# A change to a kernel

A Trainium2 kernel in raw Bass. Each change is traced through the code before it is run; then its result is given, and at the end why.

## The inputs

From the reference program:

~~~python
D_MODEL = 2048
BATCH = 1
SEQ = 256
DEPTH = 1
N_HEADS_MLA = 8
Q_LORA = 512
KV_LORA = 256
MLA_NOPE = 128
MLA_ROPE = 64
MLA_V = 128
MLA_QK = MLA_NOPE + MLA_ROPE
DIL_GROUPS = ((128, 1), (512, 4), (2048, 16))
N_DIL_GROUPS = len(DIL_GROUPS)
N_HEADS_DIL = 8
DIL_HEAD = 128
DIL_ROT = DIL_HEAD // 4
ROPE_THETA = 500000.0
D_FF = 5632
PLE_DIM = 256
EPS = 1e-6
Q_BLOCK = 128
NEG = -1e30
OFF_CQ = 0
OFF_CKV = OFF_CQ + Q_LORA
OFF_KR = OFF_CKV + KV_LORA
OFF_DIL = OFF_KR + MLA_ROPE
DIL_QKV = N_DIL_GROUPS * 3 * N_HEADS_DIL * DIL_HEAD
OFF_GATE = OFF_DIL + DIL_QKV
N_BRANCH = 2
D_IN = OFF_GATE + N_BRANCH * D_MODEL
kernel_name = "hybrid_mla_dilated_gated_macaron"
_drawn_inputs = setup_inputs
def setup_inputs(seed: int = 0) -> dict:
    key = jax.random.key(seed)
    ks = jax.random.split(key, 32)
    f32 = jnp.float32
    def nrm(k, shape, fan):
        return jax.random.normal(k, shape, f32) * fan ** -0.5
    def gain(k, shape):
        return 1.0 + 0.1 * jax.random.normal(k, shape, f32)
    Dp = DEPTH
    return {
        "x": jax.random.normal(ks[0], (BATCH, SEQ, D_MODEL), f32),
        "p": jax.random.normal(ks[1], (DEPTH, BATCH, SEQ, PLE_DIM), f32),
        "positions": jnp.arange(SEQ, dtype=jnp.int32)[None, :]
        + jax.random.randint(ks[2], (BATCH, 1), 0, 4096, dtype=jnp.int32),
        "g_ffn1": gain(ks[3], (Dp, D_MODEL)),
        "w1_gate": nrm(ks[4], (Dp, D_MODEL, D_FF), D_MODEL),
        "w1_up": nrm(ks[5], (Dp, D_MODEL, D_FF), D_MODEL),
        "w1_down": nrm(ks[6], (Dp, D_FF, D_MODEL), D_FF),
        "g_mix": gain(ks[7], (Dp, D_MODEL)),
        "w_in": nrm(ks[8], (Dp, D_MODEL, D_IN), D_MODEL),
        "g_cq": gain(ks[9], (Dp, Q_LORA)),
        "w_uq": nrm(ks[10], (Dp, Q_LORA, N_HEADS_MLA * MLA_QK), Q_LORA),
        "g_ckv": gain(ks[11], (Dp, KV_LORA)),
        "w_ukv": nrm(ks[12], (Dp, KV_LORA, N_HEADS_MLA * (MLA_NOPE + MLA_V)), KV_LORA),
        "g_q_mla": gain(ks[13], (Dp, MLA_QK)),
        "g_k_mla": gain(ks[14], (Dp, MLA_QK)),
        "g_q_dil": gain(ks[15], (Dp, N_DIL_GROUPS, DIL_HEAD)),
        "g_k_dil": gain(ks[16], (Dp, N_DIL_GROUPS, DIL_HEAD)),
        "w_br_mla": nrm(ks[17], (Dp, N_HEADS_MLA * MLA_V, D_MODEL), N_HEADS_MLA * MLA_V),
        "w_br_dil": nrm(ks[18], (Dp, N_HEADS_DIL * DIL_HEAD, D_MODEL), N_HEADS_DIL * DIL_HEAD),
        "w_o": nrm(ks[19], (Dp, D_MODEL, D_MODEL), D_MODEL),
        "g_ffn2": gain(ks[20], (Dp, D_MODEL)),
        "w2_gate": nrm(ks[21], (Dp, D_MODEL, D_FF), D_MODEL),
        "w2_up": nrm(ks[22], (Dp, D_MODEL, D_FF), D_MODEL),
        "w2_down": nrm(ks[23], (Dp, D_FF, D_MODEL), D_FF),
        "g_ple": gain(ks[24], (Dp, D_MODEL)),
        "w_ple_gate": nrm(ks[25], (Dp, D_MODEL, D_MODEL), D_MODEL),
        "w_ple_proj": nrm(ks[26], (Dp, PLE_DIM, D_MODEL), PLE_DIM),
    }
def setup_inputs(seed=0):
    import zlib
    import numpy as np
    out = dict(_drawn_inputs(seed))
    spreads = {}
    factors = {'g_cq': 6.361,
     'g_ckv': 4.235,
     'g_q_mla': 6.081,
     'g_k_mla': 6.695,
     'g_q_dil': 6.84,
     'g_k_dil': 7.211,
     'g_ple': 37.093,
     'g_ffn2': 3.411}
    for name, (base, spread) in spreads.items():
        noise = np.random.default_rng([zlib.crc32(name.encode()), seed]).standard_normal(out[name].shape)
        drawn = base * np.exp(spread * noise) if base else spread * noise
        out[name] = __import__('jax').numpy.asarray(drawn.astype(out[name].dtype))
    for name, factor in factors.items():
        out[name] = (out[name] * factor).astype(out[name].dtype)
    return out
~~~

## The kernel

This version passes the check below. Parts that the changes do not touch are left out, as marked.

~~~python
from contextlib import ExitStack
import concourse.bass as bass
from concourse import mybir
ALU = mybir.AluOpType
ACT = mybir.ActivationFunctionType
AX_X = mybir.AxisListType.X
F32 = mybir.dt.float32
F32R = mybir.dt.float32r
BF16 = mybir.dt.bfloat16
I32 = mybir.dt.int32
ds = bass.ds
P = 128
BANK = 512
SLOTS = 4
UNIT = 1024
EPS = 1e-6
PRIMED = 1
# ... lines 18 to 25 left out
        self.eng, self.sem, self.n, self.past = eng, sem, 0, 0
# ... lines 27 to 35 left out
def hybrid_layer(nc, out, x, p, positions, g_ffn1, w1_gate, w1_up, w1_down, g_mix, w_in, g_cq, w_uq,
# ... lines 37 to 39 left out
    _, S, D = x.shape
# ... lines 41 to 43 left out
    QK = g_q_mla.shape[1]
    GROUPS, HD = g_q_dil.shape[1:]
    NOPE = HD
    ROPE = QK - NOPE
    H = w_br_dil.shape[1] // HD
    ROT = HD // 4
    LAT = LQ + LKV + ROPE
    OFF_GATE = LAT + GROUPS * 3 * H * HD
    NF = inverse_frequencies.shape[1]
    T, KD, KF = S // P, D // P, FF // P
# ... lines 54 to 56 left out
    NG = LQ // P + LKV // P
    FFN_TURNS, FFN_BODY = FF // BANK, 2 * KD // 2
    MERGE_TURNS, MERGE_BODY = D // BANK, 2 * (KD // 2 + H // 2)
# ... lines 60 to 63 left out
    (U_GU1, U_DOWN1, U_LAT, U_V0, U_UQ, U_UKV, U_V1, U_QK, U_V2, U_MERGE, U_WO, U_GU2, U_DOWN2, U_PLE) = starts
    UNITS = sum(counts)
    DOWN_ORDER = (0, 1, 2, 11, 3, 4, 16, 5, 17, 6, 18, 7, 19, 8, 20, 9, 21, 10, 12, 13, 14, 15)
    DOWN_PAIRS = (11, 16, 17, 18, 19, 20, 21)
# ... lines 68 to 71 left out
    with ExitStack() as ctx:
        def sem(name):
            return ctx.enter_context(nc.semaphore(name))
        def sb(name, shape, dt=F32):
            return ctx.enter_context(nc.sbuf_tensor(name, shape, dt))
        ps = ctx.enter_context(nc.psum_tensor("ps", [P, 8, BANK], F32))
# ... lines 78 to 89 left out
        KB = 1024
# ... lines 91 to 93 left out
        def whole(name, where, shape, dt=F32):
            return nc.alloc_sbuf_tensor_at(name, shape, dt, offset=front + where)
        res = whole("res", 0, [P, T, D])
        hT = whole("hT", 16 * KB, [P, KD, 2, S], F32R)
        hTh, hTl = hT[:, :, 0, :], hT[:, :, 1, :]
# ... lines 99 to 101 left out
        def at(name, where, shape, dt=F32):
            size = 4
            for n in shape[1:]:
                size *= n
            assert where + size <= room, (name, where, size, room)
            return nc.alloc_sbuf_tensor_at(name, shape, dt, offset=base + where)
# ... lines 108 to 110 left out
        FH, FL = at("FH", 0, [P, 4, 3, P], F32R), at("FL", 6 * KB, [P, 4, 3, P], F32R)
        sums, ends = at("sums", 12 * KB, [P, 4, BANK]), at("ends", 20 * KB, [P, 4, BANK])
        TH, TL = at("TH", 28 * KB, [P, 4, BANK], F32R), at("TL", 36 * KB, [P, 4, BANK], F32R)
        whole_x, forms = at("whole_x", 28 * KB, [P, 3, 2, S]), at("forms", 36 * KB, [P, 4, 3, P])
# ... lines 115 to 117 left out
        for q in range(len(DOWN_PAIRS)):
            place, where = (at, 97 * KB) if q == 0 else (whole, 32 * KB + (q - 1) * 3 * KB) if q < 6 else (at, 92 * KB)
# ... lines 120 to 122 left out
        sg, gs = at("sg", 88 * KB, [P, T, BANK]), at("gs", 92 * KB, [P, T, BANK])
        junk = at("junk", 88 * KB, [P, UNIT])
        grow_1, grow_rest = at("grow_1", 16 * KB, [KD, P]), at("grow_rest", 17 * KB, [3 * KD + NG + 2, P])
        angle, turns, freq = (at(n, 96 * KB + 256 * j, [P, NF]) for j, n in enumerate(("angle", "turns", "freq")))
        pos_i, pos_f = at("pos_i", 96 * KB + 768, [P, T], I32), at("pos_f", 96 * KB + 800, [P, T])
        q_tok, kv_tok = at("q_tok", 0, [P, T, H * QK]), at("kv_tok", 16 * KB, [P, T, H * (NOPE + HD)])
        cTh, cTl = at("cTh", 32 * KB, [P, NG, S], F32R), at("cTl", 38 * KB, [P, NG, S], F32R)
        nT = at("nT", 32 * KB, [P, H, 2, S])
        rh = at("rh", 48 * KB, [P, T, 2, H, ROPE])
        rT = at("rT", 56 * KB, [P, 2, H // 2, S])
        sq = at("sq", 56 * KB, [P, H * QK])
        tmpA, tmpB = at("tmpA", 62 * KB, [P, H, ROPE // 2]), at("tmpB", 63 * KB, [P, H, ROPE // 2])
        k_rot = at("k_rot", 96 * KB, [P, T, ROPE])
        c_tok = at("c_tok", 88 * KB, [P, T, LAT])
        prob_m, pT_m = at("prob_m", 88 * KB, [P, 2, 2 * P]), at("pT_m", 90 * KB, [P, 2 * P])
        om = at("om", 0, [P, H, 2, S], F32R)
        omh, oml = om[:, :, 0, :], om[:, :, 1, :]
        qT, kT = at("qT", 16 * KB, [P, H, GROUPS, S]), at("kT", 40 * KB, [P, H, GROUPS, S])
        vd = at("vd", 64 * KB, [P, GROUPS, T * UNIT])
        tok = at("tok", 88 * KB, [P, T, UNIT])
        ropeA, ropeB = (at(n, 96 * KB + 512 * j, [P, H, ROT // 2]) for j, n in enumerate(("ropeA", "ropeB")))
        prob_d, pT_d = at("prob_d", 88 * KB, [P, 2, 6 * P]), at("pT_d", 94 * KB, [P, 6 * P])
        sg_first = at("sg_first", 97 * KB, [P, T, BANK])
        od = at("od", 16 * KB, [P, H, 2, S], F32R)
# ... lines 147 to 152 stand in the diff
        raw_in = [sem(f"raw_in{j}") for j in range(SLOTS)]
        hi_ready, lo_ready = sem("hi_ready"), sem("lo_ready")
        unit_done = sem("unit_done")
        x_first, x_in = sem("x_first"), [sem(f"x_in{j}") for j in range(4)]
        ident_in, row1_in, rows_in, consts_in, gains_in, p_in = (
            sem(n) for n in ("ident_in", "row1_in", "rows_in", "consts_in", "gains_in", "p_in"))
        ones_ready, gains_turned, gcol_ready, angles_ready, tables_ready = (
            sem(n) for n in ("ones_ready", "gains_turned", "gcol_ready", "angles_ready", "tables_ready"))
        ss_ready, var_ready, dev_ready, inv_ready = (sem(n) for n in ("ss_ready", "var_ready", "dev_ready", "inv_ready"))
        turned, tr_hi, tr_lo = sem("turned"), sem("tr_hi"), sem("tr_lo")
        sig_ready, am_ready, a_turned, a_raw, ah_ready, a_ready = (
            sem(n) for n in ("sig_ready", "am_ready", "a_turned", "a_raw", "ah_ready", "a_ready"))
        forms_raw, forms_hi, forms_ready, sums_ready, TH_ready, TL_ready, fast_done, p1_out, g1_free, ends_ready, ups_out, a_forms_raw, a_forms_hi, a_forms_ready, g1_out = (
            sem(n) for n in ("forms_raw", "forms_hi", "forms_ready", "sums_ready", "TH_ready", "TL_ready", "fast_done",
                             "p1_out", "g1_free", "ends_ready", "ups_out", "a_forms_raw", "a_forms_hi", "a_forms_ready", "g1_out"))
        res_ready = sem("res_ready")
        lat_tok, lat_ss, lat_var, lat_dev, lat_ready = (
            sem(n) for n in ("lat_tok", "lat_ss", "lat_var", "lat_dev", "lat_ready"))
        uq_tok, ukv_tok, uq_tok_1, ukv_tok_1 = (sem(n) for n in ("uq_tok", "ukv_tok", "uq_tok_1", "ukv_tok_1"))
        mla_sq, mla_var, mla_dev, mla_inv, mla_scaled, q_rotated, mla_ready, mla_turned, rT_q, rT_k, nT_even, nT_odd = (
            sem(n) for n in ("mla_sq", "mla_var", "mla_dev", "mla_inv", "mla_scaled", "q_rotated", "mla_ready",
                             "mla_turned", "rT_q", "rT_k", "nT_even", "nT_odd"))
        dil_tok, dil_sq, dil_ss, dil_var, dil_dev, dil_ready, dil_turned, dil_T, dil_v = (
            sem(n) for n in ("dil_tok", "dil_sq", "dil_ss", "dil_var", "dil_dev", "dil_ready", "dil_turned",
                             "dil_T", "dil_v"))
        score_done, masked, exp_done, prob_ready, prob_turned, pT_ready, pv_done, o_hi, o_lo = (
            sem(n) for n in ("score_done", "masked", "exp_done", "prob_ready", "prob_turned", "pT_ready",
# ... lines 180 to 185 stand in the diff
        dve_step = sem("dve_step")
        ssq = small[:, 0:4]
        var, dev, inv, nwt = (small[:, 4 + 2 * j:6 + 2 * j] for j in range(4))
        css, cvar, cdev, cinv, cnwt = (small[:, 12 + 4 * j:16 + 4 * j] for j in range(5))
        mss, mvar, mdev, minv, mnwt = (small[:, 32 + 32 * j:64 + 32 * j] for j in range(5))
        dss, dvar, ddev, dinv, dnwt = (small[:, 32 + 32 * j:48 + 32 * j] for j in range(5))
        s_max, s_bias, s_sum, s_inv = (small[:, 192 + 16 * j:208 + 16 * j] for j in range(4))
        kss_m = small[:, 10:12]
        FAST_TURNS, FAST_PAIRS = range(1, FFN_TURNS - 1), (1, 3, 5)
        def fast(n):
# ... lines 196 to 204 stand in the diff
            return K == KF and i < K and DOWN_ORDER[i // 2] in DOWN_PAIRS
        def fasts_down(r, half, i):
            return (r // 2) * FASTS + TURN_FASTS + half * len(DOWN_PAIRS) + DOWN_PAIRS.index(DOWN_ORDER[i // 2])
        def down_forms(r, c):
            return [(r // 2 * len(DOWN_PAIRS) + q, q, p) for q, p in enumerate(DOWN_PAIRS) if p // 2 == c]
        CHUNK_HIGHS = (4, 5, 6, 8, 9, 10, 12, 13)
        def left_blocks(K, k):
            if K == KF:
# ... lines 213 to 217 left out
        LAST = [(0, 0, BANK, 4), (0, BANK, UNIT, 5), (1, 0, BANK, 6), (1, BANK, BANK + S, 7), (1, BANK + S, UNIT, 0)]
# ... lines 219 to 222 left out
        def _(sp):
            def wide(n, j, w, k, c0, width=UNIT, waits=1):
                sp.wait_ge(lo_ready, n + waits - SLOTS)
                sp.dma_start(raw[:, j % SLOTS, 0:width], w[0, k * P:(k + 1) * P, ds(c0, width)])\
                  .then_inc(raw_in[j % SLOTS], 16)
            def square(n, j, w, k, c0, waits=1):
                if waits and not (isinstance(n, int) and n < SLOTS):
                    sp.wait_ge(lo_ready, n + waits - SLOTS)
                sp.dma_start(raw[:, j % SLOTS, :].rearrange("p (k c) -> p k c", k=2),
                             w[0, k * P:(k + 2) * P, ds(c0, BANK)].rearrange("(k p) c -> p k c", p=P))\
                  .then_inc(raw_in[j % SLOTS], 16)
            def load_x(quarter, c0=0, c1=BANK):
                landed = x_first if c1 == S else x_in[quarter]
                c0, c1 = quarter * BANK + c0, quarter * BANK + c1
                sp.dma_start(res[:, :, c0:c1], x[0, :, c0:c1].rearrange("(t p) c -> p t c", p=P))\
                  .then_inc(landed, 16)
            def load_gains():
                r0 = 0
                for g in (g_mix, g_ffn2, g_ple, g_cq, g_ckv, g_q_mla[:, 0:NOPE], g_k_mla[:, 0:NOPE]):
                    n = g.shape[1] // P
                    sp.dma_start(grow_rest[r0:r0 + n, :], g[0].rearrange("(k p) -> k p", p=P)).then_inc(rows_in, 16)
                    r0 += n
            def load_tables():
                sp.dma_start(freq[:, :], inverse_frequencies[0].partition_broadcast(P)).then_inc(consts_in, 16)
                with nc.allow_non_contiguous_dma(reason="256 positions"):
                    sp.dma_start(pos_i[:, :], positions[0].rearrange("(t p) -> p t", p=P)).then_inc(consts_in, 16)
                for dst, src in ((gq_mla, g_q_mla[0]), (gk_mla, g_k_mla[0])):
                    sp.dma_start(dst[:, :], src.partition_broadcast(P)).then_inc(gains_in, 16)
                for dst, src in ((gq_dil, g_q_dil[0]), (gk_dil, g_k_dil[0])):
                    sp.dma_start(dst[:, :, :], src.partition_broadcast(P)).then_inc(gains_in, 16)
# ... lines 253 to 269 left out
            def down(u0, w):
                for half in range(2):
                    for i in range(KF):
                        n, k, c0 = u0 + half * KF + i, place_in(KF, i), half * UNIT
                        waits = 2 if i % 2 == 0 and i >= SLOTS and fast_down(KF, i - SLOTS) else 1
                        if fast_down(KF, i):
                            square(n, i, w, k // 2 * 2, c0 + i % 2 * BANK, waits)
                        else:
                            wide(n, i, w, k, c0, UNIT, waits)
# ... lines 279 to 282 left out
            load_x(0, 0, S)
            gate_up(U_GU1, w1_gate, w1_up, 0)
            down(U_DOWN1, w1_down)
            for k in range(KD):
                wide(U_LAT + k, k, w_in, k, 0, LAT)
# ... lines 288 to 294 left out
            projection(U_V1, V_COLS + 3 * UNIT)
            projection(U_QK, Q_COLS)
            with sp.Fori(0, GROUPS - 1) as g:
                projection(U_QK + KD + g * (2 * KD), K_COLS + g * (3 * UNIT))
                projection(U_QK + 2 * KD + g * (2 * KD), Q_COLS + 3 * UNIT + g * (3 * UNIT))
            projection(U_QK + (2 * GROUPS - 1) * KD, K_COLS + (GROUPS - 1) * 3 * UNIT)
            projection(U_V2, V_COLS + (GROUPS - 1) * 3 * UNIT)
            j = 0
            for w, c0, K in ((w_in, OFF_GATE, KD), (w_in, OFF_GATE + D, KD), (w_br_mla, 0, H), (w_br_dil, 0, H)):
# ... lines 304 to 316 stand in the diff
            gate_up(U_GU2, w2_gate, w2_up, 1)
            down(U_DOWN2, w2_down)
            j = 0
            for h in range(2):
                for k in range(KD):
                    wide(U_PLE + j, j, w_ple_gate, k, h * UNIT)
                    j += 1
                for k in range(PLE // P):
                    wide(U_PLE + j, j, w_ple_proj, k, h * UNIT)
                    j += 1
            for t in range(T):
                sp.wait_ge(res_ready, PRIMED + 12 + t + 1)
                sp.dma_start(out[0, t * P:(t + 1) * P, 0:UNIT], res[:, t, 0:UNIT]).then_inc(out_done, 16)
            for n, (t, c0, c1, b) in enumerate(LAST):
                sp.wait_ge(out_ready, n + 1)
                sp.dma_start(out[0, t * P:(t + 1) * P, UNIT + c0:UNIT + c1], res[:, t, UNIT + c0:UNIT + c1])\
                  .then_inc(out_done, 16)
            sp.wait_ge(out_done, (T + len(LAST)) * 16)
        @block.gpsimd
        def _(pool):
            for s in (a_ready, res_ready, dil_turned, dil_T, dil_ready, m_ready, mprod_ready):
                pool.sem_inc(s, PRIMED)
            pool.memset(ones[:, :], 1.0).then_inc(ones_ready, 1)
        @block.tensor
        def _(pe):
# ... lines 342 to 349 left out
            def wide_unit(n, j, k, hi, lo, b0, width, K):
# ... lines 351 to 353 left out
                mm.then_inc(unit_done, 1)
            def square_unit(n, j, k, hi, lo, b0, K):
                pe.wait_ge(lo_ready, n + 1)
                s = j % SLOTS
                for t in range(T):
                    for kk in range(2):
                        xh, xl = (a[:, k + kk, t * P:(t + 1) * P] for a in (hi, lo))
                        c = slice(kk * BANK, (kk + 1) * BANK)
                        first, last = k + kk == 0, k + kk == K - 1
                        pe.matmul(ps[:, b0 + t, :], xh, wh[:, s, c], start=first, stop=False)
                        pe.matmul(ps[:, b0 + t, :], xh, wl[:, s, c], start=False, stop=False)
                        mm = pe.matmul(ps[:, b0 + t, :], xl, wh[:, s, c], start=False, stop=last)
                mm.then_inc(unit_done, 1)
            def turn_blocks(src, b0, done):
                for c in range(BANK // P):
                    for t in range(T):
                        c0 = (c % 2) * S + t * P
# ... lines 371 to 421 left out
            def fast_turn(u0, f, m):
                u, b0, b1 = u0 + m * FFN_BODY, free_bank(m), free_bank(m + 1)
# ... lines 424 to 427 left out
                for p in range(KD // 2):
# ... lines 429 to 438 left out
                    if p in FAST_PAIRS:
                        q = FAST_PAIRS.index(p)
                        forms = [(FH[:, a, q, :], FL[:, a, q, :]) for a in range(4)]
# ... lines 442 to 446 left out
            def fast_pair(n, j, p, hi, lo, forms, sum_hi, sum_lo, first, last, b0, c12, c21, b1, count):
                s, s1, ka, kb = j % SLOTS, (j + 1) % SLOTS, 2 * p, 2 * p + 1
                def product(bank, x, w, start, stop):
                    (xh, xl), (yh, yl) = x, w
                    pe.matmul(ps[:, bank, :], xh, yh, start=start, stop=False)
                    pe.matmul(ps[:, bank, :], xh, yl, start=False, stop=False)
                    return pe.matmul(ps[:, bank, :], xl, yh, start=False, stop=stop)
                def block(k, t):
                    return hi[:, k, t * P:(t + 1) * P], lo[:, k, t * P:(t + 1) * P]
                def weights(slot, c):
                    return wh[:, slot, c * BANK:(c + 1) * BANK], wl[:, slot, c * BANK:(c + 1) * BANK]
                S1, S3, S2, S4 = forms
                T1, T3, T2, T4 = ((sum_hi[:, a, :], sum_lo[:, a, :]) for a in range(4))
                pe.wait_ge(lo_ready, n + 1)
                product(b0, block(kb, 0), weights(s, 1), False, False)
                product(b1, block(ka, 0), weights(s, 0), first, last).then_inc(unit_done, 1)
                pe.wait_ge(lo_ready, n + 2)
                product(c12, S4, weights(s1, 1), False, False).then_inc(unit_done, 1)
                pe.wait_ge(TL_ready, 2 * count + 1)
                product(b1 + 2, S3, T3, first, last)
                product(b1 + 3, S1, T1, first, last)
                pe.wait_ge(TL_ready, 2 * count + 2)
                product(b1 + 1, S2, T2, first, last)
                product(c21, block(kb, 1), T4, False, False).then_inc(fast_done, 1)
# ... lines 471 to 582 left out
            def turn_heads(heads):
                for h in heads:
                    b, c0 = 4 + h % 4, h * (NOPE + HD)
# ... lines 586 to 597 left out
            for k in range(KD):
                if k == 10:
# ... lines 600 to 602 left out
                    for a in range(2):
                        for h2 in range(H // 2):
                            for t in range(T):
                                c0 = (h2 % 2) * S + t * P
# ... lines 607 to 624 left out
            def mla_values(h, t, m):
                c0 = h * (NOPE + HD) + NOPE
# ... lines 627 to 633 left out
            def qk_pass(s, a, u0, at_last=None):
                for k in range(KD):
                    if k == KD - 1 and at_last:
                        at_last()
                    if k == 11:
                        pe.wait_ge(dil_ready, PRIMED + 2 * s)
                        for h in range(H):
                            for t in range(T):
                                c0 = (4 - 4 * a) * BANK + h * S + t * P
# ... lines 643 to 646 left out
            with pe.Fori(0, GROUPS - 1) as g:
                pe.wait_ge(dil_T, PRIMED + 4 * g)
                qk_pass(2 * g + 1, 1, U_QK + KD + g * (2 * KD))
                pe.wait_ge(dil_T, PRIMED + 4 * g + 2)
                qk_pass(2 * g + 2, 0, U_QK + 2 * KD + g * (2 * KD))
            last = 2 * GROUPS - 1
            pe.wait_ge(dil_T, PRIMED + 2 * last - 2)
# ... lines 654 to 661 left out
            def first_scores():
                pe.wait_ge(dil_T, PRIMED + 4 * GROUPS)
                score(len(items), 0, dil_scores, 4)
            pe.wait_ge(dil_T, PRIMED + 2 * last)
            qk_pass(last + 1, 0, U_V2, first_scores)
            def first_gates(u):
# ... lines 668 to 670 left out
                    pe.wait_ge(gate_out, 1)
                square_unit(U_MERGE + u, u, 2 * (u % (KD // 2)), hTh, hTl, 2, KD)
            attention(len(items), dil_scores, dil_values, GROUPS, prob_d, pT_d, 4, 6, 0, first_gates)
            j = KD
            pe.wait_ge(masked, 2 * len(items))
            pe.wait_ge(pT_ready, 2 * len(items))
            for part, (hi, lo) in enumerate(((omh, oml), (odh, odl))):
                if part:
                    pe.wait_ge(o_lo, 2 * len(items))
# ... lines 680 to 705 stand in the diff
            down(U_DOWN2, aTh, aTl, KF, 3, a_ready, FFN_TURNS, lambda: last_a(1))
            j = 0
            for h in range(2):
                if h:
                    pe.wait_ge(psig_ready, 2)
                for k in range(KD):
                    if h == 0:
                        entry(3, k)
                        if k % 2 == 0:
                            pe.wait_ge(tr_lo, 2 * PAIRS[3] + k + 2)
                        if k == 10:
                            pe.wait_ge(p_in, 16)
                            pe.wait_ge(tr_lo, 2 * PAIRS[3] + KD)
                            for t in range(T):
                                for c in range(PLE // P):
                                    mm = pe.transpose(ps[:, 5, c * S + t * P:c * S + (t + 1) * P],
                                                      p_tok[:, t, c * P:(c + 1) * P], ident[:, :])
                            mm.then_inc(p_turned, 1)
                    wide_unit(U_PLE + j, j, k, hTh, hTl, 0, UNIT, KD)
# ... lines 725 to 745 left out
        def _(act):
# ... lines 747 to 757 left out
            def ahead(n, j):
                split(n + SLOTS, j)
# ... lines 760 to 762 left out
            def high(dst, g0, before, pairs, b0):
                for n, p in enumerate(pairs):
                    act.wait_ge(turned, before + p + 1)
                    for s in range(2):
                        k = 2 * p + s
                        act.activation(dst[:, k, :], ps[:, b0 + n, s * S:(s + 1) * S], ACT.Copy,
                                       scale=gcol[:, g0 + k:g0 + k + 1]).then_inc(tr_hi, 1)
# ... lines 770 to 792 left out
            def gate_up(u0, f):
                for n in range(FFN_TURNS * FFN_BODY):
                    m, v = divmod(n, FFN_BODY)
                    target = n + SLOTS
# ... lines 797 to 830 left out
            def half_split(n, j):
                s = j % SLOTS
                act.wait_ge(raw_in[s], 16 * (n // SLOTS + 1))
                act.wait_ge(unit_done, n - (SLOTS - 1))
                act.activation(wh[:, s, BANK:UNIT], raw[:, s, BANK:UNIT], ACT.Copy).then_inc(hi_ready, 1)
            def sums_high(count, src, dst):
                for a in range(2):
                    act.wait_ge(sums_ready, 2 * count + a + 1)
                    if count and a == 0:
                        act.wait_ge(fast_done, count)
                    act.activation(dst[:, 2 * a:2 * a + 2, :], src[:, 2 * a:2 * a + 2, :], ACT.Copy).then_inc(TH_ready, 1)
# ... lines 842 to 861 left out
            def turned_high(n, i, ready, dst, done):
                act.wait_ge(ready, n + 1)
                act.activation(dst[:, ds(i * 4, 4), :].rearrange("p k s -> p (k s)"), banks(6, UNIT), ACT.Copy)\
                   .then_inc(done, 1)
# ... lines 866 to 950 left out
            for t in range(T):
                for a, (c0, c1) in enumerate(((0, LQ), (LQ, LQ + LKV), (LQ + LKV, LAT))):
                    total = css[:, 2 * t + a:2 * t + a + 1] if a < 2 else kss_m[:, t:t + 1]
                    src = flat[:, 2 * t * BANK + c0:2 * t * BANK + c1]
# ... lines 955 to 973 left out
            for k in range(KD):
# ... lines 975 to 984 left out
                if k in (3, 4, 5, 6):
# ... lines 986 to 988 left out
                    for h in range(H):
                        c = (a * T + t) * H + h
                        src, step = ((q_tok, QK), (kv_tok, NOPE + HD))[a]
                        v = src[:, t, h * step:h * step + NOPE]
                        last = act.activation(v, v, ACT.Copy, scale=minv[:, c:c + 1])
# ... lines 994 to 998 left out
                if k in (11, 13):
                    for h in range((k - 11) * 2, (k - 11) * 2 + 4, 2):
                        act.wait_ge(mla_turned, 2 + h + 1)
                        for a in range(2):
                            ins = act.activation(nT[:, h, a, :], ps[:, 4 + h % 4, a * S:(a + 1) * S], ACT.Copy,
                                                 scale=gcol[:, 4 * KD + NG + a:4 * KD + NG + a + 1])
# ... lines 1005 to 1016 left out
            def follow(s, a, g, k):
                if k == 2:
                    root(dvar, ddev, dil_var, s + 1, dil_dev)
                if k == 11:
                    act.wait_ge(dil_turned, PRIMED + s + 1)
# ... lines 1022 to 1036 left out
            last = 2 * GROUPS - 1
# ... lines 1038 to 1041 left out
            for k in range(KD):
# ... lines 1043 to 1046 left out
                follow(last, 1, GROUPS - 1, k)
                if k == KD - 2:
                    exp(len(items), 0, prob_d, GROUPS, SCALE_DIL)
            def first_gates(u):
                ahead(U_MERGE + u, u)
                if u == KD // 2 - 1:
                    act.wait_ge(unit_done, U_MERGE + KD // 2)
                    for t in range(T):
                        last = act.activation(sg_first[:, t, :], ps[:, 2 + t, :], ACT.Copy, scale=inv[:, t:t + 1])
                    last.then_inc(gate_out, 1)
            attention(len(items), prob_d, pT_d, odh, GROUPS, SCALE_DIL, 6, 0, first_gates)
            def gate(b0, units, products):
                act.wait_ge(unit_done, units)
                act.wait_ge(mprod_ready, products)
                for t in range(T):
                    last = act.activation(sg[:, t, :], ps[:, b0 + t, :], ACT.Sigmoid, scale=inv[:, t:t + 1])
                last.then_inc(msig_ready, 1)
            act.wait_ge(gate_out, 1)
            act.activation(sg_first[:, :, :], sg_first[:, :, :], ACT.Sigmoid).then_inc(msig_ready, 1)
            for j in range(KD, MERGE_BODY):
                ahead(U_MERGE + j, j)
# ... lines 1068 to 1083 stand in the diff
            act.wait_ge(unit_done, U_PLE)
            act.dma_start(p_tok[:, :, :], p[0, 0].rearrange("(t p) c -> p t c", p=P)).then_inc(p_in, 16)
            j = 0
            for h in range(2):
                for k in range(KD + PLE // P):
                    if U_PLE + j + SLOTS < UNITS:
                        ahead(U_PLE + j, j)
                    if h == 0:
                        entry(3, k)
                    if h == 0 and k == 10:
                        act.wait_ge(p_turned, 1)
                        act.activation(pTh[:, :, :], ps[:, 5, :].rearrange("p (k s) -> p k s", s=S), ACT.Copy).then_inc(p_hi, 1)
                    if k == KD - 1:
                        act.wait_ge(unit_done, U_PLE + j + 1)
                        if h == 0:
                            act.wait_ge(inv_ready, 4)
                        for t in range(T):
                            if h:
                                act.wait_ge(res_ready, PRIMED + 12 + t + 1)
                            act.activation(sgp[:, t, :], banks(2 * t, UNIT), ACT.Sigmoid, scale=inv[:, t:t + 1])\
# ... lines 1104 to 1106 left out
        def _(dve):
            chain = Chain(dve, dve_step)
            def split(n, j):
                dve.wait_ge(hi_ready, n + 1)
                dve.tensor_tensor(wl[:, j % SLOTS, :], raw[:, j % SLOTS, :], wh[:, j % SLOTS, :].bitcast(F32),
                                  ALU.subtract).then_inc(lo_ready, 1)
            def ahead(n, j):
                split(n + SLOTS, j)
# ... lines 1115 to 1120 left out
            def rest(dst, hi, g0, before, pairs, b0):
                for n, p in enumerate(pairs):
                    dve.wait_ge(tr_hi, 2 * (before + p) + 2)
                    for s in range(2):
                        k = 2 * p + s
                        dve.scalar_tensor_tensor(out=dst[:, k, :], in0=ps[:, b0 + n, s * S:(s + 1) * S],
                                                 scalar=gcol[:, g0 + k:g0 + k + 1], in1=hi[:, k, :].bitcast(F32),
                                                 op0=ALU.mult, op1=ALU.subtract).then_inc(tr_lo, 1)
# ... lines 1129 to 1138 left out
            def gate_up(u0, f):
                for n in range(FFN_TURNS * FFN_BODY):
                    m, v = divmod(n, FFN_BODY)
                    target = n + SLOTS
# ... lines 1143 to 1168 left out
            def make_forms(f, step):
                hi, lo = (hT[:, 0:3 * KD // 4, a, :].rearrange("p (q k) s -> p q k s", k=4)[:, :, 2:4, :].bitcast(F32)
                          for a in range(2))
                A11, A12 = (whole_x[:, :, k, 0:P] for k in range(2))
                A21, A22 = (whole_x[:, :, k, P:S] for k in range(2))
                S1, S3, S2, S4 = (forms[:, a, :, :] for a in range(4))
# ... lines 1175 to 1187 left out
            def half_split(n, j):
                s = j % SLOTS
                dve.wait_ge(hi_ready, n + 1)
                dve.tensor_tensor(wl[:, s, BANK:UNIT], raw[:, s, BANK:UNIT], wh[:, s, BANK:UNIT].bitcast(F32),
                                  ALU.subtract).then_inc(lo_ready, 1)
            def sums_of(n, s, count, dst, free, halves):
                if count:
                    dve.wait_ge(free, halves * count)
                dve.wait_ge(raw_in[s + 1], 16 * (n // SLOTS + 1))
                B11_B12 = raw[:, s:s + 2, 0:BANK]
                B12_B22 = raw[:, s + 1, :].rearrange("p (a c) -> p a c", a=2)
                dve.tensor_tensor(dst[:, 0:2, :], B12_B22, B11_B12, ALU.subtract).then_inc(sums_ready, 1)
                dve.wait_ge(sums_ready, 2 * count + 1)
                chain(dve.tensor_tensor(dst[:, 2, :], raw[:, s + 1, BANK:UNIT], dst[:, 0, :], ALU.subtract))
                dve.tensor_tensor(dst[:, 3, :], raw[:, s, BANK:UNIT], dst[:, 2, :], ALU.subtract).then_inc(sums_ready, 1)
            def sums_rest(count, src, hi, dst):
                for a in range(2):
                    dve.wait_ge(TH_ready, 2 * count + a + 1)
                    dve.tensor_tensor(dst[:, 2 * a:2 * a + 2, :], src[:, 2 * a:2 * a + 2, :],
                                      hi[:, 2 * a:2 * a + 2, :].bitcast(F32), ALU.subtract).then_inc(TL_ready, 1)
            def first_ends(f, m):
# ... lines 1209 to 1211 left out
                both = ends[:, 3, :].unsqueeze(1).to_broadcast([P, 2, BANK])
                chain(dve.tensor_tensor(ends[:, 1:3, :], ps[:, b1 + 2:b1 + 4, :], both, ALU.add))
                dve.tensor_tensor(ends[:, 3, :], ps[:, b1 + 3, :], ends[:, 1, :], ALU.add).then_inc(g1_free, 1)
            def turn_ends(units, m):
                dve.wait_ge(unit_done, units)
                b0 = free_bank(m)
# ... lines 1218 to 1231 left out
            def chunk_forms(f, i):
                for count, q, p in down_forms(2 * f + 1, i):
# ... lines 1234 to 1236 left out
                    A11, A21, A12, A22 = (aR[:, 2 * p + k, t * P:(t + 1) * P] for k in range(2) for t in range(T))
                    S1, S3, S2 = (forms_d[q][:, a, :] for a in range(3))
# ... lines 1239 to 1271 left out
            def turned_rest(n, i, ready, dst, hi, done):
                dve.wait_ge(ready, n + 1)
                block = (dst[:, ds(i * 4, 4), :], hi[:, ds(i * 4, 4), :])
                lo, hi = (b.rearrange("p k s -> p (k s)") for b in block)
                dve.tensor_tensor(lo, banks(6, UNIT), hi.bitcast(F32), ALU.subtract).then_inc(done, 1)
# ... lines 1277 to 1468 left out
            def follow(s, a, g, k):
# ... lines 1470 to 1479 left out
                for t in range(T):
# ... lines 1481 to 1487 left out
                    if k == 4 + 2 * t:
# ... lines 1489 to 1491 left out
                        dve.wait_ge(dil_ready, PRIMED + 2 * s + t)
# ... lines 1493 to 1506 left out
            last = 2 * GROUPS - 1
            for k in range(KD):
                ahead(U_QK + last * KD + k, k)
                follow(last - 1, 0, GROUPS - 1, k)
            for k in range(KD):
                if k == KD - 1:
                    v_tile(GROUPS - 1, 0)
                if k < KD - 1:
                    ahead(U_V2 + k, k)
                follow(last, 1, GROUPS - 1, k)
# ... lines 1517 to 1519 left out
            attention(len(items), prob_d, dil_mask, odl, odh, GROUPS, SCALE_DIL, 4, 0,
                      lambda u: ahead(U_MERGE + u, u))
            def product(n, b0, src, dst, units):
                dve.wait_ge(msig_ready, n)
                dve.wait_ge(unit_done, units)
                both = "p t c -> p (t c)"
                dve.tensor_tensor(dst[:, :, :].rearrange(both), banks(b0, UNIT), src[:, :, :].rearrange(both), ALU.mult)\
                   .then_inc(mprod_ready, 1)
# ... lines 1528 to 1554 stand in the diff
            j = 0
            for h in range(2):
                for k in range(KD + PLE // P):
                    if U_PLE + j + SLOTS < UNITS:
                        ahead(U_PLE + j, j)
                    if h == 0:
                        entry(3, k)
                    if h == 0 and k == 10:
                        dve.wait_ge(p_hi, 1)
                        dve.tensor_tensor(pTl[:, :, :], ps[:, 5, :].rearrange("p (k s) -> p k s", s=S),
                                          pTh[:, :, :].bitcast(F32), ALU.subtract).then_inc(p_lo, 1)
                    j += 1
                if h == 0:
                    dve.wait_ge(unit_done, U_PLE + j)
                    for t in range(T):
                        dve.wait_ge(psig_ready, t + 1)
                        part, dst = sgp[:, t, :], res[:, t, 0:UNIT]
                        dve.tensor_tensor(part, part, banks(4 + 2 * t, UNIT), ALU.mult).then_inc(psig_used, 1)
                        dve.wait_ge(psig_used, t + 1)
                        dve.tensor_tensor(dst, dst, part, ALU.add).then_inc(res_ready, 1)
            for n, (t, c0, c1, b) in enumerate(LAST):
                dve.wait_ge(last_done, n + 1)
                dve.wait_ge(psig_ready, T + t + 1)
                part, dst = sgp[:, t, c0:c1], res[:, t, UNIT + c0:UNIT + c1]
# ... lines 1579 to 1581 left out
                dve.tensor_tensor(dst, dst, part, ALU.add).then_inc(out_ready, 1)
# ... lines 1583 to 1586 left out
    P, NEG, THETA = 128, -1e30, 500000.0
# ... lines 1588 to 1616 left out
~~~

## The check

Each version is built for the chip and then run in the instruction-level simulator with its race detector on. The run must end, and the outputs must be finite and agree with the reference within bounds. A version can fail by a data race, a semaphore race, a deadlock, NaN or inf, wrong values, a read of memory that it has not written, or a refusal by the build. The simulator fills memory that was never written with NaN and refuses most reads of bytes that still belong to an earlier tile. The race detector takes semaphore waits and drains, with what follows from them, as order. Queue order serves between TensorE's matmuls and transposes, except in the row-tile case below; on another engine it does not order a compute instruction's write after an earlier compute instruction's read, whatever the distance. It also counts as data races, when nothing orders them, two engines on one PSUM bank and 32-partition quadrant, reads included; two matmuls from different row tiles of one tiling mode into one bank and quadrant; and two Pool instructions in which different Q7 cores both read or both write the same 16 partitions, the cores being counted from each operand's start partition. A wait on an engine's compute instruction covers its earlier compute instructions. Most reads of SBUF or PSUM bytes last written under another tensor's name are refused, padding included.

## Change 1, to the kernel above

~~~diff
--- before.py
+++ after.py
@@ -147,6 +147,12 @@
         odh, odl = od[:, :, 0, :], od[:, :, 1, :]
         mTh, mTl = at("mTh", 48 * KB, [P, KD, S], F32R), at("mTl", 64 * KB, [P, KD, S], F32R)
         am = at("am", 80 * KB, [P, T, BANK])
+        ends_m = at("ends_m", 84 * KB, [P, 4, BANK])
+        TH_m, TL_m = at("TH_m", 32 * KB, [P, 4, BANK], F32R), at("TL_m", 40 * KB, [P, 4, BANK], F32R)
+        sums_m = at("sums_m", 40 * KB, [P, 4, BANK])
+        whole_m, forms_m = at("whole_m", 32 * KB, [P, 3, 2, S]), at("forms_m", 40 * KB, [P, 4, 3, P])
+        FH_m = at("FH_m", 96 * KB, [P, 4, 3, P], F32R)
+        FL_m = [at(f"FL_m{a}", where * KB, [P, 2, 3, P], F32R) for a, where in enumerate((60, 76))]
         sgp = at("sgp", 0, [P, T, UNIT])
         p_tok = at("p_tok", 16 * KB, [P, T, PLE])
         pTh, pTl = at("pTh", 18 * KB, [P, PLE // P, S], F32R), at("pTl", 20 * KB, [P, PLE // P, S], F32R)
@@ -180,6 +186,8 @@
                              "pv_done", "o_hi", "o_lo"))
         gate_out, msig_ready, mprod_ready, m_sum, m_turned, mh_ready, m_ready = (
             sem(n) for n in ("gate_out", "msig_ready", "mprod_ready", "m_sum", "m_turned", "mh_ready", "m_ready"))
+        m_forms_raw, m_forms_hi, m_forms_ready, m_p1_out, m_g1_free, m_ends = (
+            sem(n) for n in ("m_forms_raw", "m_forms_hi", "m_forms_ready", "m_p1_out", "m_g1_free", "m_ends"))
         p_turned, p_hi, p_lo, psig_ready, psig_used, last_done, last_used, out_ready, out_done = (
             sem(n) for n in ("p_turned", "p_hi", "p_lo", "psig_ready", "psig_used", "last_done", "last_used",
                              "out_ready", "out_done"))
@@ -196,9 +204,17 @@
             m, v = divmod(n, FFN_BODY)
             return n < FFN_TURNS * FFN_BODY and m in FAST_TURNS and v // 2 in FAST_PAIRS
         TURN_FASTS = len(FAST_TURNS) * len(FAST_PAIRS)
-        FASTS = TURN_FASTS + 2 * len(DOWN_PAIRS)
+        FFN_FASTS = TURN_FASTS + 2 * len(DOWN_PAIRS)
+        MERGE_PAIRS, GATES = (2, 4, 6), 2 * (KD // 2)
+        FASTS = FFN_FASTS + (MERGE_TURNS - 1) * len(MERGE_PAIRS)
         def fasts(f, m, index=0):
             return f * FASTS + (m - 1) * len(FAST_PAIRS) + index
+        def fast_merge(n):
+            i, v = divmod(n - U_MERGE, MERGE_BODY)
+            return 1 <= i < MERGE_TURNS and v < GATES and v // 2 in MERGE_PAIRS
+        def fasts_merge(n):
+            i, v = divmod(n - U_MERGE, MERGE_BODY)
+            return FFN_FASTS + (i - 1) * len(MERGE_PAIRS) + MERGE_PAIRS.index(v // 2)
         def place_in(K, i):
             return 2 * DOWN_ORDER[i // 2] + i % 2 if K == KF else i
         def fast_down(K, i):
@@ -304,13 +320,15 @@
                 for k in range(0, K, 2):
                     square(U_MERGE + j, j, w, k, c0)
                     j += 1
-            with sp.Fori(1, MERGE_TURNS) as i:
-                j = 0
-                for w, c0, K in ((w_in, OFF_GATE, KD), (w_br_mla, 0, H), (w_in, OFF_GATE + D, KD), (w_br_dil, 0, H)):
-                    for k in range(0, K, 2):
-                        waits = 2 if j == KD // 2 - 1 else 0 if j == KD // 2 else 1
-                        square(U_MERGE + i * MERGE_BODY + j, j, w, k, c0 + i * BANK, waits)
-                        j += 1
+            for i in range(1, MERGE_TURNS):
+                for v in range(MERGE_BODY):
+                    n = U_MERGE + i * MERGE_BODY + v
+                    waits = 2 if fast_merge(n - SLOTS) and n % 2 == 0 else 1
+                    if v < GATES:
+                        square(n, v, w_in, v // 2 * 2, OFF_GATE + v % 2 * D + i * BANK, waits)
+                    else:
+                        square(n, v, w_br_mla if v < GATES + H // 2 else w_br_dil, (v - GATES) % (H // 2) * 2,
+                               i * BANK, waits)
             with sp.Fori(0, 2) as i:
                 for k in range(KD):
                     wide(U_WO + i * KD + k, k, w_o, k, i * UNIT)
@@ -680,26 +698,35 @@
                 for k in range(0, H, 2):
                     square_unit(U_MERGE + j, j, k, hi, lo, 4 + 2 * part, H)
                     j += 1
-            with pe.Fori(1, MERGE_TURNS) as i:
-                j = 0
-                for part, (src, K, b0) in enumerate(((hT, KD, 0), (om, H, 4), (hT, KD, 2), (od, H, 6))):
-                    if part == 0:
-                        pe.wait_ge(msig_ready, 2 * i - 1)
-                    if part == 1:
-                        pe.wait_ge(mprod_ready, PRIMED + 2 * i - 1)
-                    if part == 2:
-                        pe.wait_ge(msig_ready, 2 * i)
-                    if part == 3:
+            for i in range(1, MERGE_TURNS):
+                u = U_MERGE + i * MERGE_BODY
+                if i == 1:
+                    pe.wait_ge(msig_ready, 2)
+                else:
+                    pe.wait_ge(m_ends, 2 * (i - 1))
+                for p in range(KD // 2):
+                    if p == MERGE_PAIRS[0]:
+                        pe.wait_ge(m_forms_ready, 1)
                         pe.wait_ge(mprod_ready, PRIMED + 2 * i)
                         pe.wait_ge(m_ready, PRIMED + i)
-                    for k in range(0, K, 2):
-                        if part == 1 and k == 0:
+                    if p in MERGE_PAIRS:
+                        q = MERGE_PAIRS.index(p)
+                        forms = [(FH_m[:, a, q, :], FL_m[a // 2][:, a % 2, q, :]) for a in range(4)]
+                        fast_pair(u + 2 * p, 2 * p, p, hTh, hTl, forms, TH_m, TL_m, q == 0, q == len(MERGE_PAIRS) - 1,
+                                  0, 2, 1, 4, fasts_merge(u + 2 * p))
+                    else:
+                        square_unit(u + 2 * p, 2 * p, 2 * p, hTh, hTl, 0, KD)
+                        if p == 0:
                             pe.wait_ge(m_sum, i)
                             pe.wait_ge(m_ready, PRIMED + i - 1)
                             turn_blocks(gs, 6, m_turned)
-                        square_unit(U_MERGE + i * MERGE_BODY + j, j, k, src[:, :, 0, :], src[:, :, 1, :], b0, K)
-                        j += 1
-            pe.wait_ge(msig_ready, 2 * MERGE_TURNS)
+                        square_unit(u + 2 * p + 1, 2 * p + 1, 2 * p, hTh, hTl, 2, KD)
+                pe.wait_ge(m_g1_free, i)
+                for part, (hi, lo) in enumerate(((omh, oml), (odh, odl))):
+                    for k in range(0, H, 2):
+                        v = GATES + part * (H // 2) + k // 2
+                        square_unit(u + v, v, k, hi, lo, 4 + 2 * part, H)
+            pe.wait_ge(m_ends, 2 * (MERGE_TURNS - 1))
             down(U_WO, mTh, mTl, KD, 2, m_ready, 0, last_m)
             gate_up(U_GU2, 1)
             pe.wait_ge(sig_ready, 2 * T * FFN_TURNS)
@@ -1068,16 +1095,32 @@
                 if j == KD:
                     act.wait_ge(prob_turned, 2 * len(items))
                     gate(2, U_MERGE + KD, PRIMED)
-            with act.Fori(0, MERGE_TURNS - 1) as i:
-                for j in range(MERGE_BODY):
-                    n = U_MERGE + MERGE_BODY + i * MERGE_BODY + j
-                    ahead(n, j)
-                    if j == KD // 2 - 1:
-                        gate(0, n + 1, PRIMED + 2 * i + 2)
-                    if j == KD // 2:
-                        turned_high(i, i, m_turned, mTh, mh_ready)
-                    if j == MERGE_BODY // 2 + KD // 2 - 1:
-                        gate(2, n + 1, PRIMED + 2 * i + 3)
+                if j == MERGE_BODY - 4:
+                    act.wait_ge(m_forms_raw, 1)
+                    act.wait_ge(mprod_ready, PRIMED + 1)
+                    act.activation(FH_m[:, :, :, :], forms_m[:, :, :, :], ACT.Copy).then_inc(m_forms_hi, 1)
+            for i in range(1, MERGE_TURNS):
+                for v in range(MERGE_BODY):
+                    n = U_MERGE + i * MERGE_BODY + v
+                    target = n + SLOTS
+                    if fast_merge(target) and target % 2:
+                        half_split(target, target)
+                        sums_high(fasts_merge(target), sums_m, TH_m)
+                    else:
+                        ahead(n, v)
+                    if v == 0:
+                        turned_high(i - 1, i - 1, m_turned, mTh, mh_ready)
+                    if v == 2 * MERGE_PAIRS[-1] + 1:
+                        act.wait_ge(fast_done, fasts_merge(n) + 1)
+                        act.wait_ge(mprod_ready, PRIMED + 2 * i)
+                        act.activation(ends_m[:, 0, :], ps[:, 4, :], ACT.Copy).then_inc(m_p1_out, 1)
+                    if v == GATES + 1:
+                        for a in range(2):
+                            act.wait_ge(m_ends, 2 * (i - 1) + a + 1)
+                            for t in range(T):
+                                last = act.activation(ends_m[:, 2 * a + t, :], ends_m[:, 2 * a + t, :], ACT.Sigmoid,
+                                                      scale=inv[:, t:t + 1])
+                            last.then_inc(msig_ready, 1)
             down(U_WO, KD, 2, last_m)
             gate_up(U_GU2, 1)
             down(U_DOWN2, KF, 3, lambda k: last_a(1, k))
@@ -1528,27 +1571,70 @@
             def merged(i):
                 dve.wait_ge(mprod_ready, PRIMED + 2 * i + 2)
                 dve.tensor_tensor(gs[:, :, :], gs[:, :, :], am[:, :, :], ALU.add).then_inc(m_sum, 1)
+            def merge_forms(step):
+                hi, lo = (hT[:, 4:KD, a, :].rearrange("p (q k) s -> p q k s", k=4)[:, :, 0:2, :].bitcast(F32)
+                          for a in range(2))
+                A11, A12 = (whole_m[:, :, k, 0:P] for k in range(2))
+                A21, A22 = (whole_m[:, :, k, P:S] for k in range(2))
+                S1, S3, S2, S4 = (forms_m[:, a, :, :] for a in range(4))
+                if step == 0:
+                    chain(dve.tensor_tensor(whole_m[:, :, :, :], hi, lo, ALU.add))
+                if step == 1:
+                    chain(dve.tensor_tensor(S1, A21, A22, ALU.add))
+                    dve.tensor_tensor(S3, A11, A21, ALU.subtract)
+                if step == 2:
+                    chain(dve.tensor_tensor(S2, S1, A11, ALU.subtract))
+                    dve.tensor_tensor(S4, A12, S2, ALU.subtract).then_inc(m_forms_raw, 1)
+                if step == 5:
+                    dve.wait_ge(m_forms_hi, 1)
+                    for a in range(2):
+                        low = dve.tensor_tensor(FL_m[a][:, :, :, :], forms_m[:, 2 * a:2 * a + 2, :, :],
+                                                FH_m[:, 2 * a:2 * a + 2, :, :].bitcast(F32), ALU.subtract)
+                    low.then_inc(m_forms_ready, 1)
+            def first_ends_m(i):
+                dve.wait_ge(m_p1_out, i)
+                chain(dve.tensor_tensor(ends_m[:, 3, :], ps[:, 5, :], ends_m[:, 0, :], ALU.add))
+                both = ends_m[:, 3, :].unsqueeze(1).to_broadcast([P, 2, BANK])
+                chain(dve.tensor_tensor(ends_m[:, 1:3, :], ps[:, 6:8, :], both, ALU.add))
+                dve.tensor_tensor(ends_m[:, 3, :], ps[:, 7, :], ends_m[:, 1, :], ALU.add).then_inc(m_g1_free, 1)
+            def turn_ends_m(units):
+                dve.wait_ge(unit_done, units)
+                for a in range(2):
+                    dve.tensor_tensor(ends_m[:, 2 * a:2 * a + 2, :], ps[:, 2 * a:2 * a + 2, :],
+                                      ends_m[:, 2 * a:2 * a + 2, :], ALU.add).then_inc(m_ends, 1)
             for j in range(KD, MERGE_BODY):
+                if j == MERGE_BODY - 1:
+                    product(2, 6, sg, am, U_MERGE + j + 1)
+                    merged(0)
                 ahead(U_MERGE + j, j)
+                merge_forms(j - KD)
                 if j == KD + H // 2 - 1:
                     dve.wait_ge(pv_done, 2 * len(items))
                     dve.wait_ge(prob_turned, 2 * len(items))
                     product(1, 4, sg_first, gs, U_MERGE + j + 1)
-                if j == MERGE_BODY - 1:
-                    product(2, 6, sg, am, U_MERGE + j + 1)
-            merged(0)
-            with dve.Fori(0, MERGE_TURNS - 1) as i:
-                for j in range(MERGE_BODY):
-                    n = U_MERGE + MERGE_BODY + i * MERGE_BODY + j
-                    ahead(n, j)
-                    if j == KD // 2:
-                        turned_rest(i, i, mh_ready, mTl, mTh, m_ready)
-                    if j == MERGE_BODY // 2 - 1:
-                        dve.wait_ge(m_turned, i + 1)
-                        product(2 * i + 3, 4, sg, gs, n + 1)
-                    if j == MERGE_BODY - 1:
-                        product(2 * i + 4, 6, sg, am, n + 1)
-                merged(i + 1)
+            for i in range(1, MERGE_TURNS):
+                for v in range(MERGE_BODY):
+                    n = U_MERGE + i * MERGE_BODY + v
+                    target = n + SLOTS
+                    if v == MERGE_BODY - 1:
+                        product(2 * i + 2, 6, ends_m[:, 2:4, :], am, n + 1)
+                        merged(i)
+                    if fast_merge(target) and target % 2:
+                        half_split(target, target)
+                        sums_rest(fasts_merge(target), sums_m, TH_m, TL_m)
+                    else:
+                        ahead(n, v)
+                    if v == 0:
+                        turned_rest(i - 1, i - 1, mh_ready, mTl, mTh, m_ready)
+                    if fast_merge(target) and target % 2 == 0:
+                        sums_of(target + 1, target % SLOTS, fasts_merge(target), sums_m, fast_done, 1)
+                    if v == 2 * MERGE_PAIRS[-1] + 1:
+                        first_ends_m(i)
+                    if v == GATES:
+                        turn_ends_m(n)
+                    if v == GATES + H // 2 - 1:
+                        dve.wait_ge(m_turned, i)
+                        product(2 * i + 1, 4, ends_m[:, 0:2, :], gs, n + 1)
             down(U_WO, KD, 2, 1.0, last_m)
             gate_up(U_GU2, 1)
             down(U_DOWN2, KF, 3, 0.5, lambda k: last_a(1, k))
~~~

### Trace

1. The diff, hunk by hunk.
 - Tensors: `ends_m` 84–92 KB, `TH_m` 32–40, `TL_m` and `sums_m` both 40–48, `whole_m` 32–38, `forms_m` 40–46, `FH_m` 96–102, `FL_m` 60–63 and 76–79.
 - Six semaphores, `m_forms_raw` to `m_ends`.
 - Counts: `FASTS` grows by 3·3 = 9; `fast_merge` and `fasts_merge` are new.
 - Load queue: merge turns 1–3 unrolled, gate units interleaved, then om and od units.
 - TensorE: fast pairs p = 2, 4, 6 on banks 0–3 with extra products on 4–7; new waits.
 - ScalarE: `FH_m`, `half_split`, `sums_high`, the bank-4 copy and sigmoids inside `ends_m`.
 - VectorE: `merge_forms`, sums, ends, and products reading `ends_m`.

2. Constants: KD = 16, H = 8, MERGE_BODY = 24, MERGE_TURNS = 4, GATES = 16. In a turn, v = 0..15 are gates (even first, odd second), 16..19 om, 20..23 od. The load column `OFF_GATE + v % 2 * D + i * BANK` and rows `v // 2 * 2` agree with TensorE's `2 * p`. At v = 21 the row is (21−16)%4·2 = 2, and TensorE has part 1, k = 2. These agree.

3. Is the algebra right? Slot s holds B11, B21; slot s1 holds B12, B22. `sums_of` gives T1 = B12−B11, T3 = B22−B12, T2 = B22−T1, T4 = B21−T2. `merge_forms` slices `hT[:, 4:KD]` in fours, first two of each: blocks 4,5, 8,9, 12,13, which are pairs 2, 4, 6. S1 = A21+A22, S3 = A11−A21, S2 = S1−A11, S4 = A12−S2. The call's `0, 2, 1, 4` puts A12·B21 in bank 0, S4·B22 in 2, A22·T4 in 1, P1 in 4, S2T2 in 5, S3T3 in 6, S1T1 in 7. Ends: row 0 = P1, row 3 = P1+bank 5, rows 1,2 = that plus banks 6,7, row 3 = bank 7 + row 1. Rows 0..3 meet banks 0..3 as C11, C21, C12, C22. Rows 0:2 are the first gate for t = 0, 1, multiplying om in banks 4 and 5. Correct.

4. Shared counters. FFN 1 uses 0..FFN_FASTS−1, merge the next 9, and FFN 2 starts at `f * FASTS`. `sums_ready`, `TH_ready`, `TL_ready`, `fast_done` thus stay consecutive.

5. Do `sums_m` and `TL_m` on the same bytes break? `sums_rest` half a waits `TH_ready` 2·count+a+1, set by ScalarE after reading that half; it reads `sums_m` and writes `TL_m` at equal addresses. Row 0's other reader is chained, and row 2's reader carries the second `sums_ready`. The next `sums_of` waits `fast_done` ≥ count, after TensorE read `TL_m`; it rewrites rows 0:2 before reading row 0. `sums_high` also waits `fast_done` before rewriting `TH_m`. Closed, names included.

6. `forms_m` under `sums_m`: VectorE reads `forms_m` at j = 21 and writes `sums_m` at turn 1, v = 0. Between them, at j = 23, `merged(0)` waits `mprod_ready` PRIMED+2, raised by VectorE's own product 2, later than j = 21. That orders the write after the read. ScalarE's read is behind `m_forms_hi`. `whole_m` under `TH_m` is behind `sums_ready`.

7. Earlier owners. `whole_m` and `forms_m` cover qT and kT at j = 16, 18; these are score operands, and VectorE's attention, which handles every score, comes first (its body is left out). `FL_m` at 76 KB covers vd; j = 19 waits `pv_done` 2·len(items), and `FL_m` is written at j = 21. `FH_m` covers pT_d's end and sg_first; ScalarE waits `mprod_ready` PRIMED+1, which follows that `pv_done` wait and product 1's read of sg_first. `ends_m` covers sg; ScalarE's write waits PRIMED+2·i.

8. `FL_m` lies in mTh/mTl blocks 12–14. Turns 1, 2, 3 write blocks 0–3, 4–7, 8–11; 12–15 are written by `last_m`, after transposes queued behind all fast pairs. `FH_m` ends at 102 KB; `room` is in lines left out, and the largest printed end before is 101 KB (sg_first). The total cannot be formed, so this stays a residual.

9. Slots and raw. At v = 0 the target is 4: a full split, then `sums_of`; at v = 1 target 5: `half_split`, then `sums_rest`. Slot 0 is still read by `sums_of` after its own `lo_ready`; the load of v = 8 uses waits = 2, needing unit 5's `lo_ready`, a later VectorE instruction. Unit 5 skips its first half; `fast_pair` reads only `weights(s1, 1)`. Last pair: targets 12, 13 at v = 8, 9, same form. At turn 3, v = 20 the target has i = 4, so it is ordinary.

10. PSUM. Turn 1 begins after `msig_ready` 2 and, for banks 0–1, after the `o_lo` 2·len(items) that TensorE waited for before turn 0's od units, later turns after `m_ends` 2(i−1), so banks 0–3 have been read. Transposes to 6,7 wait `m_sum` i, after the od product. Pair 2 waits `mprod_ready` PRIMED+2i and `m_ready` PRIMED+i, freeing banks 4–7. ScalarE reads bank 4 after the third `fast_done`; VectorE reads 5–7 after `m_p1_out`. Unit 16 waits `m_g1_free` i. The copy and adds use at most one PSUM tensor each, which the Trainium skill's "PSUM — Partial Sum Buffer" page requires.

11. Is `turn_ends_m` ordered after the last add of `first_ends_m`, which reads row 1 and writes row 3? `unit_done` n covers only units to v = 15, whose splits precede v = 13; that wait alone does not order it. But at v = 16 `ahead(n, v)` runs first and waits `hi_ready` for unit 20. Its slot belongs to unit 16, and ScalarE's printed rule (`half_split`) is `unit_done, n - (SLOTS - 1)`; the full split's own line is left out, but overwriting that `wh` slot needs the same. Unit 16 is behind TensorE's `m_g1_free` wait. So the chain closes the hazard.

12. Deadlock? Turn 0: VectorE j = 19 needs units through 19, already split; ScalarE j = 20 waits that product; VectorE j = 21 waits `m_forms_hi`. Turn 1: unit 0's split came at j = 20; `m_sum` 1 came at j = 23 before its `ahead`, whose unit 3 is not needed earlier. `turned_rest` precedes `sums_of` at v = 0, so `m_ready` 2 arrives. At v = 4 `sums_of` waits the first pair's `fast_done`, whose inputs came by v = 1. At v = 13 the third pair's came by v = 9. At v = 23 `product` waits `msig_ready` 2i+2, given at ScalarE's v = 17. Turn 3 leaves `m_ends` 6, `m_sum` 4. No cycle.

13. Reuse on VectorE: `am` is rewritten at v = 23 after the v = 19 wait on `m_turned` i, which follows `m_sum` i; `gs` has the same wait. `ends_m` rows are rewritten after `merged` waited for both products. ScalarE's in-place sigmoid waits `m_ends`, and the products wait `msig_ready` 2i+1, 2i+2.

14. Forecast: no fault follows from the printed lines. The riskiest new access is `turn_ends_m` on `ends_m` rows 1 and 3, closed by `ahead(n, v)` at v = 16 through `pe.wait_ge(m_g1_free, i)`. The remaining risks are the unseen `room` against 102 KB and an ordering inside left-out lines. A pass is expected.

Verdict before the run: it passes the check (chance of passing: 77 in 100).

### Result

The version passed the check. It also gave the right result on a Trainium2 chip.

## Why change 1 passed

A near version failed with a data race:

~~~text
RaceCondition: Single-core race (core 0)
READ(raw_51) without proper synchronization with prior op WRITE(raw_51) that updates raw_in0 to 1920, but this READ only waited on raw_in0 >= 1904. The prior op is SDMA packets on HWDGE queue of SP (qSPDynamicHW) engines 0,1,2,3,4,5,6,7,8,9,10,11,12,13,14,15 (#496 on engine 0).
Prior Instruction I-1252 :  SP DMACopy wait:S[lo_ready]>=473 out=[dt.float32@raw_51_set:[[4096, 128], [512, 2], [1, 512]]] in=[dt.float32@in_w_br_mla_set+512:[[2048, 128], [262144, 2], [1, 512]]] queue=qSPDynamicHW mode=Copy oob_is_err=True cce_op=AluOpType.bypass single_packet=False ant_dge_precooked=True  update:S[raw_in0]+=16
[cut]
~~~

From that version to this one:

~~~diff
--- before.py
+++ after.py
@@ -322,12 +322,12 @@
                     j += 1
             for i in range(1, MERGE_TURNS):
-                for v in range(GATES):
+                for v in range(MERGE_BODY):
                     n = U_MERGE + i * MERGE_BODY + v
-                    square(n, v, w_in, v // 2 * 2, OFF_GATE + v % 2 * D + i * BANK,
-                           2 if fast_merge(n - SLOTS) and n % 2 == 0 else 1)
-                for part, w in enumerate((w_br_mla, w_br_dil)):
-                    for k in range(0, H, 2):
-                        v = GATES + part * (H // 2) + k // 2
-                        square(U_MERGE + i * MERGE_BODY + v, v, w, k, i * BANK)
+                    waits = 2 if fast_merge(n - SLOTS) and n % 2 == 0 else 1
+                    if v < GATES:
+                        square(n, v, w_in, v // 2 * 2, OFF_GATE + v % 2 * D + i * BANK, waits)
+                    else:
+                        square(n, v, w_br_mla if v < GATES + H // 2 else w_br_dil, (v - GATES) % (H // 2) * 2,
+                               i * BANK, waits)
             with sp.Fori(0, 2) as i:
                 for k in range(KD):
~~~

The place most likely to break is the load that refills a slot `sums_of` is still reading. In a fast pair the even unit gets a full split, which raises `lo_ready`; after that split VectorE's `sums_of` still reads `raw[:, s:s+2, 0:BANK]` and `raw[:, s, BANK:UNIT]`. A refill that waits only for the even unit's `lo_ready` is therefore too early. Pairs 2, 4 and 6 hold units v = 4, 8, 12, refilled by loads v = 8, 12, 16.

The near version gave the `waits` of 2 only to gate loads, so v = 8 and 12 had it, but v = 16, an om load, used the default 1. The message names that load: `in_w_br_mla_set+512` is i = 1, and 1920 = 16·120 with `lo_ready>=473` makes n = 476. The count 473 is unit 472's own split; the read had waited for 1904 = 16·119, unit 472's data. The cut message does not name the reader; likely it is `sums_of` for 472 and 473.

Here `waits = 2 if fast_merge(n - SLOTS) and n % 2 == 0 else 1` covers every v, so the load waits for 474, raised by 473's `half_split`, which VectorE issues after `sums_of`. The check's rule that a wait on an engine's compute instruction covers its earlier compute instructions decides it.

The trace in hindsight. Step 9 decided it: it saw `sums_of` reading slot 0 after its own `lo_ready` and the load of v = 8 using `waits = 2`. For the last pair it said only "same form" and did not name the v = 16 om load, the one the near version got wrong.

Step 7 is false in one value: "at j = 16, 18". `merge_forms(j - KD)` writes `forms_m` first at j = 17 (step 1, S1 and S3), then at j = 18; its conclusion stands.

Step 11 rested on the left-out full split of ScalarE, step 7 on VectorE's left-out attention, and step 8 left `room` open. The accepted build settles the room for 102 KB; the clean check finds no race in this version's ordering.

To carry over. When a helper reads a load slot after the increment that normally frees it, check every load that refills such a slot, including those of the next operand after the last special unit, for the larger wait.
